# A change to a kernel

A Trainium2 kernel in raw Bass. Each change is traced through the code before it is run; then its result is given, and at the end why.

## The inputs

From the reference program:

~~~python
D_MODEL = 2048
BATCH = 1
SEQ = 256
DEPTH = 2
N_MIXERS = 2
N_MOBA = (DEPTH + 1) // 2
N_RET = DEPTH // 2
MOBA_HEAD_DIM = 128
MOBA_HEADS = D_MODEL // MOBA_HEAD_DIM
MOBA_BLOCK = 256
MOBA_TOPK = 3
MOBA_Q_CHUNK = 32
ROPE_THETA = 10000.0
RET_HEADS = max(4, D_MODEL // 256)
RET_QK_DIM = D_MODEL // RET_HEADS
RET_V_DIM = 2 * D_MODEL // RET_HEADS
RET_CHUNK = 256
GN_EPS = 1e-5
FFN_DIM = 256 * ((8 * D_MODEL // 3 + 255) // 256)
CONV_WIDTH = 3
LN_EPS = 1e-5
DEEPNORM_ALPHA = (2 * DEPTH) ** 0.25
DEEPNORM_BETA = (8 * DEPTH) ** -0.25
PAD_MULT = math.lcm(MOBA_BLOCK, RET_CHUNK, MOBA_Q_CHUNK)
kernel_name = "moba_retnet_convffn_deepnorm_hybrid"
_drawn_inputs = setup_inputs
def setup_inputs(seed: int = 0) -> dict:
    key = jax.random.key(seed)
    ks = jax.random.split(key, 14)
    D, F = D_MODEL, FFN_DIM
    nrm = lambda k, shape, scale: jax.random.normal(k, shape, jnp.float32) * scale
    return {
        "x": nrm(ks[0], (BATCH, SEQ, D), 1.0),
        "moba_wqkv": nrm(ks[1], (N_MOBA, D, 3 * D), D ** -0.5),
        "moba_wo": nrm(ks[2], (N_MOBA, D, D), D ** -0.5 * DEEPNORM_BETA),
        "ret_wq": nrm(ks[3], (N_RET, D, RET_HEADS * RET_QK_DIM), D ** -0.5),
        "ret_wk": nrm(ks[4], (N_RET, D, RET_HEADS * RET_QK_DIM), D ** -0.5),
        "ret_wv": nrm(ks[5], (N_RET, D, RET_HEADS * RET_V_DIM), D ** -0.5),
        "ret_wg": nrm(ks[6], (N_RET, D, RET_HEADS * RET_V_DIM), D ** -0.5),
        "ret_wo": nrm(ks[7], (N_RET, RET_HEADS * RET_V_DIM, D),
                      (RET_HEADS * RET_V_DIM) ** -0.5 * DEEPNORM_BETA),
        "ffn_w_in": nrm(ks[8], (DEPTH, D, 2 * F), D ** -0.5),
        "ffn_conv_w": nrm(ks[9], (DEPTH, CONV_WIDTH, 2 * F), CONV_WIDTH ** -0.5),
        "ffn_conv_b": nrm(ks[10], (DEPTH, 2 * F), 0.01),
        "ffn_w_out": nrm(ks[11], (DEPTH, F, D), F ** -0.5 * DEEPNORM_BETA),
        "ln_g": 1.0 + nrm(ks[12], (DEPTH, 2, D), 0.02),
        "ln_b": nrm(ks[13], (DEPTH, 2, D), 0.02),
    }
def setup_inputs(seed=0):
    import zlib
    import numpy as np
    out = dict(_drawn_inputs(seed))
    spreads = {}
    factors = {'ffn_conv_b': 8.0}
    for name, (base, spread) in spreads.items():
        noise = np.random.default_rng([zlib.crc32(name.encode()), seed]).standard_normal(out[name].shape)
        drawn = base * np.exp(spread * noise) if base else spread * noise
        out[name] = __import__('jax').numpy.asarray(drawn.astype(out[name].dtype))
    for name, factor in factors.items():
        out[name] = (out[name] * factor).astype(out[name].dtype)
    return out
~~~

## The kernel

This version passes the check below. Parts that the changes do not touch are left out, as marked.

~~~python
from contextlib import ExitStack
import concourse.bass as bass
import numpy as np
from concourse import mybir
F32 = mybir.dt.float32
F32R = mybir.dt.float32r
ALU = mybir.AluOpType
ACT = mybir.ActivationFunctionType
AX_X = mybir.AxisListType.X
P = 128
D = 2048
SEQ = 256
# ... lines 13 to 15 left out
COLS = 512
CK = 2
CHUNK = CK * COLS
RING = 4
HEADS = D // P
GROUP = COLS // P
# ... lines 22 to 24 left out
F = 256 * ((8 * D // 3 + 255) // 256)
FT = F // P
FSTEPS = F // COLS
NBLK = D // COLS
# ... lines 29 to 31 left out
PIECE = CK * P
# ... lines 33 to 37 left out
X_LOADS = [slice(0, 1), slice(1, CK)] + [slice(k, k + CK) for k in range(CK, KT, CK)]
STORES = [(0, slice(c, c + COLS)) for c in range(0, D, COLS)] + [
    (1, slice(c, c + COLS)) for c in range(0, D - COLS, COLS)] + [
    (1, slice(c, c + PIECE)) for c in range(D - COLS, D, PIECE)]
TOKENS, FEATURES, WIDE = (0, 0), (16, 48), (48, 0)
SLOT = CHUNK + 64
AHEAD = 4
SHORT = 2 * RING - 2
FIRST_DONE = [None, 1, 2, 3, 4]
XCH = KT // CK
RCH = 2 * D // P // CK
HCH = FT // CK
XQ, RQ = XCH // RING, RCH // RING
UNITS = 4
ITEMS = 7
PLAIN_BLOCK = HCH - 2 * UNITS
# ... lines 54 to 63 stand in the diff
TAPS = 6
PAIRED = (2, 4)
def item_of(pair, i):
    for u, at in enumerate(UNIT_AT[pair]):
        if at <= i < at + ITEMS:
            return u, i - at
    return None
def plain_of(pair, i):
    n, p = divmod(i - ITEMS * sum(at + ITEMS <= i for at in UNIT_AT[pair]), PLAIN_BLOCK)
    return n, 2 * UNITS + p
def stage_item(layer, i):
    for pair in (2 * layer, 2 * layer + 1):
        at = i - PAIR * (pair % 2)
# ... lines 77 to 80 left out
    return sum(stage_item(layer, j) is not None for j in range(i % RING, i, RING))
# ... lines 82 to 90 left out
Q_OUT0 = Q_FFN0 + 2 * FSTEPS * XQ - 1
# ... lines 92 to 95 left out
Q_OUT1 = Q_FFN1 + 2 * FSTEPS * XQ - 1
TURNS = Q_OUT1 + 2 * PQ
EARLY_FROM = [None, (Q_WO + 2 * XQ, XCH), (Q_OUT0 + PQ, PAIR_EARLY[1]), (Q_RWO + 3 * RQ, RCH - 2 * RING),
              (Q_OUT1 + PQ, PAIR_EARLY[3])]
LAST_CHUNK = [None, 2 * XCH, PAIR, RCH, PAIR - RING]
N_WO = GROUPS
N_FFN0 = N_WO + NBLK // 2
N_OUT0 = N_FFN0 + FSTEPS
# ... lines 104 to 106 left out
N_OUT1 = N_FFN1 + FSTEPS
# ... lines 108 to 112 left out
NC_RET = NC_FFN0 + FSTEPS
# ... lines 114 to 117 left out
UNIT_COLS = [(t, slice(n * COLS, (n + 1) * COLS)) for t, n in TURNED]
# ... lines 119 to 121 left out
    turn, first = EARLY_FROM[stage]
    return RING * turn + first + 3 * s + 2
def build_trunk(nc, x, x_by_feature, weights, attn_tab, causal, ident_in, ret_tab, decay_tab, conv_in, ln_g, ln_b, out):
    with ExitStack() as ctx:
        def sb(name, shape, dt=F32):
            return ctx.enter_context(nc.sbuf_tensor(name, shape, dt))
        def sem(name):
            return ctx.enter_context(nc.semaphore(name))
        sums = sb("sums", [P, UNITS, 4, CK, P])
        sums_at = nc.sbuf_base - 4 * UNITS * 4 * CK * P
# ... lines 132 to 135 left out
        raw = sb("raw", [P, RING, CK, COLS])
# ... lines 137 to 155 left out
        idle_tile = nc.alloc_sbuf_tensor_at("idle_tile", [P, 3 * P], F32R, offset=sums_at)
# ... lines 157 to 160 left out
        side_at = nc.sbuf_base - word * 2 * D
        ln_stats = sb("ln_stats", [P, TT, NBLK + 1, 6])
        def views(start, *parts):
            size = word * (2 * FT * SEQ if start == arena_at else 2 * D)
            got, at = [], 0
            for name, shape, dt in parts:
                got.append(nc.alloc_sbuf_tensor_at(name, shape, dt, offset=start + at))
                at += word * int(np.prod(shape[1:]))
            assert at <= size, (name, at)
            return got
        ln_gain, ln_bias = views(side_at, ("ln_gain", [P, D], F32), ("ln_bias", [P, D], F32))
# ... lines 172 to 179 stand in the diff
        rot_a, rot_b, decay_sb = views(side_at, ("rot_a", [P, 4, SEQ], F32), ("rot_b", [P, 4, SEQ], F32),
                                       ("decay_sb", [P, RHEADS, SEQ], F32))
        o_hi, o_lo, q_t, k_t, v_sb, arot_a, arot_b, acos, asin, mask, probs, probs_t = views(
            arena_at, ("o_hi", [P, HEADS, SEQ], F32R), ("o_lo", [P, HEADS, SEQ], F32R),
            ("q_t", [P, GROUP, SEQ], F32), ("k_t", [P, GROUP, SEQ], F32), ("v_sb", [P, TT, COLS], F32),
            ("arot_a", [P, GROUP, SEQ], F32), ("arot_b", [P, GROUP, SEQ], F32),
            ("acos", [P, SEQ], F32), ("asin", [P, SEQ], F32), ("mask", [P, P], F32),
            ("probs", [P, 2, 3 * P], F32), ("probs_t", [P, 2, 3 * P], F32))
        hid_hi, hid_lo = views(arena_at, ("hid_hi", [P, FT, SEQ], F32R), ("hid_lo", [P, FT, SEQ], F32R))
        y_hi, y_lo, qk_r, rv_hi, rv_lo, gate, gy, s_t, rcos, rsin = views(
            arena_at, ("y_hi", [P, 2 * KT, SEQ], F32R), ("y_lo", [P, 2 * KT, SEQ], F32R),
            ("qk_r", [P, 2, 2, SEQ], F32), ("rv_hi", [P, TT, COLS], F32R), ("rv_lo", [P, TT, COLS], F32R), ("gate", [P, TT, COLS], F32),
            ("gy", [P, TT, COLS], F32), ("s_t", [P, 3 * P], F32), ("rcos", [P, SEQ], F32),
            ("rsin", [P, SEQ], F32))
        s_hi, s_lo = views(side_at, ("s_hi", [P, 3 * P], F32R), ("s_lo", [P, 3 * P], F32R))
        x_t, = views(arena_at, ("x_t", [P, KT, SEQ], F32))
        def early_views(stage, hi_at, lo_at, start=arena_at):
            return [nc.alloc_sbuf_tensor_at(f"early_{n}{stage}", [P, RING, CK, COLS], F32R, offset=start + at)
# ... lines 198 to 201 left out
        acc_ab, acc_cm = [ctx.enter_context(nc.psum_tensor(n, [P, 4, COLS], F32)) for n in ("acc_ab", "acc_cm")]
        acc_a, acc_b, acc_c, mid = acc_ab[:, 0:2], acc_ab[:, 2:4], acc_cm[:, 0:2], acc_cm[:, 2:4]
        def parts(s, place):
            return [w[:, s, at:at + CHUNK].rearrange("p (k n) -> p k n", k=CK)
                    for w, at in zip((w_hi, w_lo), place)]
# ... lines 207 to 210 left out
        def merged(*slots):
            out_slots = {}
            for one in slots:
                for s, steps in one.items():
                    out_slots.setdefault(s, []).extend(steps)
            return out_slots
        x_in = [sem(f"x_in{q}") for q in range(len(X_LOADS))]
        raw_in = [sem(f"raw_in{s}") for s in range(RING)]
        tables_in = sem("tables_in")
        conv_par_in = sem("conv_par_in")
        ident_in_sem = sem("ident_in_sem")
        ret_tables_in = sem("ret_tables_in")
        ln_params_in = sem("ln_params_in")
        out_stored = sem("out_stored")
        hi_ready = sem("hi_ready")
        lo_ready = sem("lo_ready")
        products = sem("products")
        first_tile = sem("first_tile")
        a_free, b_free, c_free = sem("a_free"), sem("b_free"), sem("c_free")
        h_in = sem("h_in")
        x_turned, x_hi_done, x_ready = sem("x_turned"), sem("x_hi_done"), sem("x_ready")
        arot_part, arot_done = sem("arot_part"), sem("arot_done")
        scores, masked, maxed, neg_maxed = sem("scores"), sem("masked"), sem("maxed"), sem("neg_maxed")
        exps, inverted, normed = sem("exps"), sem("inverted"), sem("normed")
        p_turned, p_copied, o_done, o_hi_done, o_ready = (
            sem("p_turned"), sem("p_copied"), sem("o_done"), sem("o_hi_done"), sem("o_ready"))
        gate_turned = sem("gate_turned")
        conv_copied, conv_start, conv_tap, gelu_done, gated, hid_hi_done, hid_ready = (
            sem("conv_copied"), sem("conv_start"), sem("conv_tap"), sem("gelu_done"), sem("gated"), sem("hid_hi_done"),
            sem("hid_ready"))
        summed, ln_stat, ln_mean, ln_eps, ln_scale, ln_part, ln_done = (
            sem("summed"), sem("ln_stat"), sem("ln_mean"), sem("ln_eps"), sem("ln_scale"),
            sem("ln_part"), sem("ln_done"))
        rrot_part, rrot_done, rscores, decayed, y_done, gn_stat, gn_mean, gn_eps, gn_scale, gn_done = (
            sem("rrot_part"), sem("rrot_done"), sem("rscores"), sem("decayed"), sem("y_done"),
            sem("gn_stat"), sem("gn_mean"), sem("gn_eps"), sem("gn_scale"), sem("gn_done"))
        y_gated, y_turned, y_hi_done, y_ready = (
            sem("y_gated"), sem("y_turned"), sem("y_hi_done"), sem("y_ready"))
        half0_in, half0_hi, half0_ready = sem("half0_in"), sem("half0_hi"), sem("half0_ready")
        half1_in, half1_hi, half1_ready = sem("half1_in"), sem("half1_hi"), sem("half1_ready")
        tile0_hi, tile0_ready = sem("tile0_hi"), sem("tile0_ready")
        rv_rounded, s_rounded, s_ready = sem("rv_rounded"), sem("s_rounded"), sem("s_ready")
# ... lines 253 to 259 stand in the diff
        def store(engine, i):
            t, cols = STORES[i]
            engine.wait_ge(ln_done, NORMS * 3 + i + 1)
            engine.dma_start(out[t * P:(t + 1) * P, cols], h[:, t, cols]).then_inc(out_stored, 16)
        @block.sync
        def _(sp):
            def load(s, chunk):
                sp.dma_start(raw[:, s], weights[chunk]).then_inc(raw_in[s], 16)
            def load_x(q):
                sp.dma_start(x_t[:, X_LOADS[q]], x_by_feature[:, X_LOADS[q]]).then_inc(x_in[q], 16)
            def load_half(s, k, signal):
                sp.dma_start(raw[:, s, k], weights[s, :, k]).then_inc(signal, 16)
            load_half(0, 0, half0_in)
            load_half(0, 1, raw_in[0])
            load_x(2)
            load_half(1, 0, half1_in)
            load_half(1, 1, raw_in[1])
            for s in range(2, RING):
                load_x(1 + s)
                load(s, s)
            for q in range(1 + RING, len(X_LOADS)):
                load_x(q)
            def load_turns(first, turns):
                with sp.Fori(0, turns) as i:
                    for s in range(RING):
# ... lines 285 to 293 stand in the diff
                for i in range(RING * turns):
# ... lines 295 to 307 stand in the diff
                sp.wait_ge(lo_ready, RING * Q_RET - RING + s + 1)
                sp.sem_inc(raw_in[s], 16 * skipped(0, RING * (2 * PQ + 1) + s))
                load(s, RING * Q_RET + s)
            load_turns(Q_RET, Q_OUT1 - 1 - Q_RET)
            load_pairs(1, Q_OUT1, 2 * PQ)
            for i in range(0, len(STORES), 2):
                store(sp, i)
        @block.tensor
        def _(pe):
            def multiply_tile(acc, t, weight_parts, xh, xl, kt, first, cols=slice(0, COLS), bank=None):
                o = acc[:, t if bank is None else bank, 0:cols.stop - cols.start]
                c = slice(t * P, (t + 1) * P)
                wh, wl = [w[:, :, cols] for w in weight_parts]
                for k in range(CK):
                    pe.matmul(o, xh[:, kt + k, c], wh[:, k], start=first and k == 0, stop=False,
                              skip_group_check=True)
                    pe.matmul(o, xh[:, kt + k, c], wl[:, k], start=False, stop=False, skip_group_check=True)
                    done = pe.matmul(o, xl[:, kt + k, c], wh[:, k], start=False, stop=True,
                                     skip_group_check=True)
                return done
            def multiply_feature(acc, slot, k, xh, xl, kt, first):
                wh, wl = parts(slot, FEATURES)
                for f in range(4):
                    o = by_feature(acc)[:, f]
                    c = slice(f * P, (f + 1) * P)
                    pe.matmul(o, wh[:, k, c], xh[:, kt, :], start=first and f % 2 == 0, stop=False,
                              skip_group_check=True)
                    pe.matmul(o, wh[:, k, c], xl[:, kt, :], start=False, stop=False, skip_group_check=True)
                    last = pe.matmul(o, wl[:, k, c], xh[:, kt, :], start=False, stop=True, skip_group_check=True)
                return last
            def multiply(acc, count, s, xh, xl, kt, feature_major, first, counts=1):
                pe.wait_ge(lo_ready, count)
                if feature_major:
                    for k in range(CK):
                        last = multiply_feature(acc, s, k, xh, xl, kt + k, first and k == 0)
                else:
                    for t in range(TT):
                        last = multiply_tile(acc, t, parts(s, TOKENS), xh, xl, kt, first)
                last.then_inc(products, counts)
            def product(turn, chunks, acc, free, used, xh, xl, feature_major, slots={}, ready=None, at=0,
# ... lines 348 to 355 left out
                for s in range(chunks - hold):
                    if ready is not None:
                        pe.wait_ge(ready[0], ready[1](s))
                    multiply(acc, count(s), (at + s) % RING, xh, xl, CK * (first + s), feature_major,
                             first + s == 0, counts(s))
                    for step in slots.get(s, ()):
                        step()
                if hold:
                    for s in range(chunks - hold, chunks):
                        pe.wait_ge(lo_ready, count(s))
                        done = multiply_tile(acc, 0, parts((at + s) % RING, TOKENS), xh, xl, CK * s, False)
                    done.then_inc(first_tile, 1)
                    for s in range(chunks - hold, chunks):
                        multiply_tile(acc, 1, parts((at + s) % RING, TOKENS), xh, xl, CK * s,
# ... lines 370 to 372 left out
            def last_product(turn):
                eh, el = early[4]
                split = HCH - 2 * RING
                def held_chunk(s, acc, t, cols=slice(0, COLS), bank=None, first=False):
                    if s < RING:
                        weight_parts = eh[:, s], el[:, s]
                    else:
                        i = PAIR - 3 * RING + s
                        weight_parts = parts(i % RING, TOKENS)
                        pe.wait_ge(lo_ready, RING * turn + position(i, PAIR_EARLY[3]) + 1)
                    return multiply_tile(acc, t, weight_parts, hid_hi, hid_lo, CK * (split + s), first, cols, bank)
                pe.wait_ge(lo_ready, early_position(4, RING - 1) + 1)
# ... lines 385 to 390 left out
                pe.wait_ge(pair_sum, TAPS * 4 - 2)
# ... lines 392 to 398 left out
            def wide_multiply(acc, turn, s):
                pe.wait_ge(lo_ready, RING * turn + (s % RING + 1))
                wh, wl = parts(s % RING, WIDE)
                for k in range(CK):
                    for f in range(4):
# ... lines 404 to 407 left out
                        last = pe.matmul(acc[:, f, SEQ:2 * SEQ], wl[:, k, c], x_hi[:, CK * s + k, :],
                                         start=False, stop=True, skip_group_check=True)
                last.then_inc(products, 1)
# ... lines 411 to 420 left out
            def first_product():
                pe.wait_ge(idle_set, 1)
                idle_matmuls(IDLE)
                wh, wl = parts(0, FEATURES)
# ... lines 425 to 434 left out
                pe.wait_ge(lo_ready, 1)
# ... lines 436 to 440 left out
                pe.wait_ge(lo_ready, 2)
                multiply_feature(acc_a, 1, 1, x_hi, x_lo, CK + 1, False).then_inc(products, 1)
# ... lines 443 to 445 left out
            def turn_unit(stage, u):
# ... lines 447 to 450 left out
                for f in range(4):
                    last = pe.transpose(unit_bank(u)[:, f], h[:, t, n * COLS + f * P:n * COLS + (f + 1) * P],
                                        ident[:])
                last.then_inc(x_turned, 1)
            def held_units(stage):
                return {2: [lambda: turn_unit(stage, 0)], 1: [lambda: turn_unit(stage, 1)]}
            def early_product(stage, turn, used):
# ... lines 458 to 460 left out
                pe.wait_ge(lo_ready, early_position(stage, RING - 1) + 1)
# ... lines 462 to 467 left out
                for s in range(RING):
                    kt = CK * (RING + s)
                    pe.wait_ge(lo_ready, RING * turn + s + 1)
                    for t in range(TT):
                        pe.wait_ge(x_ready, PIECES * stage + 4 + s // 2 * TT + t + 1)
                        last = multiply_tile(acc_a, t, parts(s, TOKENS), x_hi, x_lo, kt, False)
                        if s == 1 and t == 0:
                            turn_unit(stage, 7)
                    last.then_inc(products, 1)
# ... lines 477 to 483 left out
            def head_turn(g, i, free=None, count=None):
# ... lines 485 to 488 left out
                for c in range(3):
                    last = pe.transpose(mid[:, 1, c * P:(c + 1) * P], probs[:, i % 2, c * P:(c + 1) * P], ident[:])
                last.then_inc(p_turned, 1)
# ... lines 492 to 524 left out
            def unit_item(pair, turn, u, m):
                i = UNIT_AT[pair][u] + m
                pe.wait_ge(lo_ready, RING * turn + i + 1)
                wh, wl = parts(i % RING, TOKENS)
# ... lines 529 to 536 left out
                else:
                    pe.wait_ge(sum_ready, UNITS * (pair // 2) + u + 1)
# ... lines 539 to 541 left out
                for k in range(CK):
                    pe.matmul(bank, xh[k], wh[:, k], start=starts and k == 0, stop=False, skip_group_check=True)
                    pe.matmul(bank, xh[k], wl[:, k], start=False, stop=False, skip_group_check=True)
                    last = pe.matmul(bank, xl[k], wh[:, k], start=False, stop=True, skip_group_check=True)
                last.then_inc(products, 1)
            def pair_product(pair, turn, n_out, nb_out, nc_out, chunks, held=None):
# ... lines 548 to 558 left out
                for i in range(chunks):
                    if item_of(pair, i) is not None:
                        u, m = item_of(pair, i)
                        if (u, m) == (0, 0):
                            pe.wait_ge(c_free, nc_out)
                            if pair:
                                pe.wait_ge(pair_sum, TAPS * pair - 2)
# ... lines 566 to 570 left out
                    if pair % 2 == 0 and n == 0:
                        pe.wait_ge(hid_ready, FSTEPS * layer + chunk // 2 + 1)
                    pe.wait_ge(lo_ready, count(i))
                    for t in range(TT):
                        last = plain_tile(i, t)
                    last.then_inc(products, counts(i))
                if held is not None:
                    for i in range(chunks, PAIR):
                        pe.wait_ge(lo_ready, count(i))
# ... lines 580 to 585 left out
            def ffn(layer, q_in, n_in, nc_in, q_out, n_out, nb_out, last):
                stage = 2 * layer + 1
                early_product(stage, q_in, n_in)
                def turn_gate():
                    pe.wait_ge(conv_copied, 2 * FSTEPS * layer + 1)
# ... lines 591 to 609 left out
            def retention_scores(hd):
                pe.wait_ge(rrot_done, 2 * hd + 2)
                for m in range(TT):
                    for d in range(2):
                        last = pe.matmul(mid[:, 0, m * SEQ:SEQ + m * P], qk_r[:, 1, d, m * P:(m + 1) * P],
                                         qk_r[:, 0, d, m * P:SEQ], start=d == 0, stop=d == 1,
                                         skip_group_check=True)
                last.then_inc(rscores, 1)
            def retention_values(hd):
                pe.wait_ge(s_ready, hd + 1)
                pe.wait_ge(a_free, N_RET + hd + 1)
                for o, c, t, first in ((1, 0, 0, True), (0, 1, 0, True), (0, 2, 1, False)):
# ... lines 622 to 624 left out
                    last = pe.matmul(mid[:, o], s_lo[:, c], rv_hi[:, t], start=False, stop=True,
                                     skip_group_check=True)
                last.then_inc(y_done, 1)
            def retention_turn(hd):
                pe.wait_ge(y_gated, hd + 1)
                o = by_feature(mid)
                for f in range(4):
                    for t in range(TT):
                        last = pe.transpose(o[:, f, t * P:(t + 1) * P], gy[:, t, f * P:(f + 1) * P], ident[:])
                last.then_inc(y_turned, 1)
# ... lines 635 to 653 left out
        def _(act):
            def copy(o, i):
                return act.activation(o, i, ACT.Copy)
            def round_chunk(turn, at, slot, place):
                act.wait_ge(raw_in[at % RING], 16 * (turn + at // RING) + 16)
                copy(parts(slot, place)[0], raw[:, at % RING]).then_inc(hi_ready, 1)
# ... lines 660 to 668 left out
            def round_early(stage, s):
                at = early_position(stage, s)
                act.wait_ge(raw_in[at % RING], 16 * (at // RING) + 16)
                copy(early[stage][0][:, s], raw[:, at % RING]).then_inc(hi_ready, 1)
# ... lines 673 to 679 left out
            def ln_slots(stage, first):
                return {first + 2 * n: [lambda n=n: load_ln_params(stage, n)] for n in range(NBLK)}
            def round_x(p):
                act.wait_ge(x_in[p + 1], 16)
                copy(x_hi[:, CK * p:CK * p + CK], x_t[:, CK * p:CK * p + CK]).then_inc(x_hi_done, 1)
            def round_unit(stage, u):
                t, n = TURNED[u]
                act.wait_ge(x_turned, NORMS * (stage - 1) + u + 1)
                copy(x_hi[:, 4 * n:4 * n + 4, t * P:(t + 1) * P], unit_bank(u)).then_inc(x_hi_done, 1)
# ... lines 689 to 703 left out
            copy(x_hi[:, 0], x_t[:, 0]).then_inc(tile0_hi, 1)
            act.wait_ge(half0_in, 16)
            copy(parts(0, FEATURES)[0][:, 0], raw[:, 0, 0]).then_inc(half0_hi, 1)
            act.wait_ge(x_in[1], 16)
            copy(x_hi[:, 1], x_t[:, 1]).then_inc(x_hi_done, 1)
            act.wait_ge(raw_in[0], 16)
            copy(parts(0, FEATURES)[0][:, 1], raw[:, 0, 1]).then_inc(hi_ready, 1)
            round_x(1)
            act.wait_ge(half1_in, 16)
            copy(parts(1, FEATURES)[0][:, 0], raw[:, 1, 0]).then_inc(half1_hi, 1)
            act.wait_ge(raw_in[1], 16)
            copy(parts(1, FEATURES)[0][:, 1], raw[:, 1, 1]).then_inc(hi_ready, 1)
# ... lines 716 to 725 left out
            def head_copy(g, i):
                act.wait_ge(p_turned, GROUP * g + i + 1)
                copy(probs_t[:, i % 2], mid[:, 1, 0:3 * P]).then_inc(p_copied, 1)
            def values_copy(dst, acc, free):
                copy(dst[:], acc).then_inc(free, 1)
            def head_round(g, i):
                hd = GROUP * g + i
                act.wait_ge(o_done, hd + 1)
                copy(o_hi[:, bass.ds(hd, 1), :], mid[:, 1:2, 0:SEQ]).then_inc(o_hi_done, 1)
# ... lines 735 to 753 left out
            def load_residual():
                for n in range(NBLK):
                    c = slice(n * COLS, (n + 1) * COLS)
                    act.dma_start(h[:, :, c], x[:, c].rearrange("(t p) n -> p t n", p=P)).then_inc(h_in, 16)
            stream(Q_ATTN, XCH, behind=merged(x_slots(), {1: [load_tables]}), place=FEATURES, then=FEATURES)
# ... lines 759 to 765 left out
            stream(Q_WO + XQ, XCH, ln_slots(1, 0))
            stream(Q_WO + 2 * XQ, 2 * XCH - RING, behind=early_slots(1, 0), early_at=EARLY_FROM[1][1])
            def conv_first_part(acc):
                copy(conv_u[:], acc[:, :, 0:SEQ]).then_inc(conv_copied, 1)
# ... lines 770 to 776 left out
            def ffn(layer, q_in, n_in, nc_in, q_out, last):
# ... lines 778 to 781 left out
                def gate_feature():
                    act.wait_ge(gate_turned, layer + 1)
                    copy(conv_u[:], by_feature(acc_b)).then_inc(a_free, 1)
                def gate_start(i):
                    conv_last_tap(layer, 4 * i, a_free, n_in + i, conv_g)
                def gelu(i):
                    act.wait_ge(conv_tap, 16 * (FSTEPS * layer + i) + 8)
# ... lines 789 to 791 left out
                def round_hidden(i):
                    act.wait_ge(gated, FSTEPS * layer + i + 1)
                    copy(hid_hi[:, bass.ds(4 * i, 4), :], conv_v[:]).then_inc(hid_hi_done, 1)
# ... lines 795 to 802 left out
                stream(q_in + 1 + XQ, XCH, merged(behind_value(0), {
                    XCH - 1: [lambda: conv_first_part(acc_ab)]}), place=WIDE, then=WIDE)
                with act.Fori(0, FSTEPS - 2) as i:
                    turn = q_in + 1 + 2 * XQ + 2 * XQ * i
                    stream(turn, XCH, value_block(i + 1), place=WIDE, then=WIDE)
                    stream(turn + XQ, XCH, merged(behind_value(i + 1), {
                        XCH - 1: [lambda: conv_first_part(acc_ab)]}), place=WIDE, then=WIDE)
                stream(q_out - XQ, XCH, value_block(FSTEPS - 1), place=WIDE, then=TOKENS)
                def round_sums(u):
                    act.wait_ge(sum_done, 4 * UNITS * layer + 4 * UNITS)
                    copy(sum_parts[:, u, :, 0], sums[:, u].rearrange("p j k n -> p (j k) n")).then_inc(sum_hi_done, 1)
                def round_item(pair, u, m):
# ... lines 815 to 825 stand in the diff
                        act.wait_ge(products, RING * turn + position(s, early_at) + 1)
                        for step in slots.get(s, ()):
                            step()
                        at = position(s + RING, early_at)
                        item = stage_item(layer, PAIR * (pair % 2) + at)
                        if item is not None:
                            round_item(pair + (at >= PAIR), *item)
                        else:
                            one = PAIR * (pair % 2) + at
                            act.wait_ge(raw_in[one % RING], 16 * (q_out + one // RING + 1 - skipped(layer, one)))
                            copy(parts(s % RING, TOKENS)[0], raw[:, one % RING]).then_inc(hi_ready, 1)
                        for step in behind.get(s, ()):
                            step()
                def round_pair_early(stage, s):
                    at = early_position(stage, s)
                    one = at - RING * q_out
                    act.wait_ge(raw_in[at % RING], 16 * (q_out + one // RING + 1 - skipped(layer, one)))
                    copy(early[stage][0][:, s], raw[:, at % RING]).then_inc(hi_ready, 1)
                def pair_early_slots(stage):
                    return {EARLY_FROM[stage][1] + 2 * s + 1 - RING: [lambda s=s: round_pair_early(stage, s)]
                            for s in range(RING)}
                def copy_p1():
                    copy(pair_p1[:], acc_c[:, 0]).then_inc(p1_copied, 1)
                first, second, stage = 2 * layer, 2 * layer + 1, 2 * layer + 2
# ... lines 850 to 856 stand in the diff
                act.dma_start(rcos[:], ret_tab[0]).then_inc(ret_tables_in, 16)
                act.dma_start(rsin[:], ret_tab[1]).then_inc(ret_tables_in, 16)
                act.dma_start(decay_sb[:], decay_tab.rearrange("h p n -> p h n")).then_inc(ret_tables_in, 16)
            def make_gate():
                act.activation(gate[:], acc_c, ACT.Silu).then_inc(c_free, 1)
            def round_y(hd):
                act.wait_ge(y_turned, hd + 1)
                copy(y_hi[:, bass.ds(4 * hd, 4), :], by_feature(mid)).then_inc(y_hi_done, 1)
            def round_scores(hd):
                act.wait_ge(decayed, TT * hd + TT)
                copy(s_hi[:], s_t[:]).then_inc(s_rounded, 1)
# ... lines 868 to 876 left out
            stream(Q_RET_LOOP + 2 * XQ, XCH, merged(tail, {XCH - 1: [values]}), then=FEATURES)
            with act.Fori(0, RHEADS - 2) as hd:
                tail = retention_head(hd + 1)
                stream(Q_RET_LOOP + 5 * XQ + 3 * XQ * hd, XCH, merged(tail, {XCH - 1: [values]}), then=FEATURES)
            tail = retention_head(RHEADS - 1)
            stream(Q_RWO, RCH, tail)
            stream(Q_RWO + RQ, RCH, ln_slots(3, 0))
# ... lines 884 to 890 left out
        def _(pool):
# ... lines 892 to 913 left out
        def _(dve):
            def split_chunk(turn, at, slot, place):
                dve.wait_ge(hi_ready, RING * turn + at + 1)
                wh, wl = parts(slot, place)
                dve.tensor_tensor(wl, raw[:, at % RING], wh.bitcast(F32), ALU.subtract).then_inc(lo_ready, 1)
# ... lines 919 to 927 left out
            def split_early(stage, s):
                at = early_position(stage, s)
                dve.wait_ge(hi_ready, at + 1)
                eh, el = early[stage]
                dve.tensor_tensor(el[:, s], raw[:, at % RING], eh[:, s].bitcast(F32),
                                  ALU.subtract).then_inc(lo_ready, 1)
# ... lines 934 to 936 left out
            def low_x(p):
                dve.wait_ge(x_hi_done, p + 1)
                c = slice(CK * p, CK * p + CK)
                dve.tensor_tensor(x_lo[:, c], x_t[:, c], x_hi[:, c].bitcast(F32),
                                  ALU.subtract).then_inc(x_ready, 1)
            def low_unit(stage, u):
# ... lines 943 to 945 left out
                dve.tensor_tensor(x_lo[:, k, c], unit_bank(u), x_hi[:, k, c].bitcast(F32),
                                  ALU.subtract).then_inc(x_ready, 1)
            def low_part(o, a, hi, signal):
                dve.tensor_tensor(o, a, hi.bitcast(F32), ALU.subtract).then_inc(signal, 1)
            wh, wl = parts(0, FEATURES)
# ... lines 951 to 956 left out
            dve.wait_ge(hi_ready, 1)
            low_part(wl[:, 1], raw[:, 0, 1], wh[:, 1], lo_ready)
            low_x(1)
            wh, wl = parts(1, FEATURES)
            dve.wait_ge(half1_hi, 1)
            low_part(wl[:, 0], raw[:, 1, 0], wh[:, 0], half1_ready)
            dve.wait_ge(hi_ready, 2)
# ... lines 964 to 999 left out
            def head_low(g, i):
                hd = GROUP * g + i
                dve.wait_ge(o_hi_done, hd + 1)
                dve.tensor_tensor(o_lo[:, bass.ds(hd, 1), :], mid[:, 1:2, 0:SEQ],
                                  o_hi[:, bass.ds(hd, 1), :].bitcast(F32), ALU.subtract).then_inc(o_ready, 1)
# ... lines 1005 to 1019 left out
            def residual(stage, n, acc, free, used):
# ... lines 1021 to 1027 left out
                for t in range(TT):
                    dve.bn_stats(ln_stats[:, t, bass.ds(n, 1), :].rearrange("p a s -> p (a s)"),
                                 h[:, t, bass.ds(COLS * n, COLS)]).then_inc(ln_stat, 1)
            def last_residual(stage, t, done, count, wait=True):
                c = slice(D - COLS, D)
                dve.wait_ge(done, count)
                if stage in PAIRED:
                    dve.wait_ge(pair_sum, TAPS * stage)
# ... lines 1036 to 1048 left out
            def center(stage, i, t, c):
                dve.scalar_tensor_tensor(out=h[:, t, c], in0=h[:, t, c], scalar=ln_mv[:, t, 0:1],
                                         in1=ln_gain[:, c], op0=ALU.subtract, op1=ALU.mult).then_inc(ln_part, 1)
# ... lines 1052 to 1096 left out
            def last_layer_norm(stage):
# ... lines 1098 to 1104 left out
                last = slice(D - COLS, D)
                def half_residual(n, done, count):
                    c = slice(D - COLS + n * COLS // 2, D - COLS + (n + 1) * COLS // 2)
                    dve.wait_ge(done, count)
                    dve.tensor_tensor(h[:, 1, c], h[:, 1, c], acc_c[:, n, 0:COLS // 2], ALU.add).then_inc(half_summed, 1)
# ... lines 1110 to 1115 left out
                dve.tensor_tensor(h[:, 1, last], h[:, 1, last], acc_b[:, 1], ALU.add).then_inc(b_free, 1)
# ... lines 1117 to 1152 left out
            def ffn(layer, q_in, n_in, nc_in, q_out, n_out, nb_out, last):
                def gate_taps(i):
                    conv_taps(layer, 2 * (FSTEPS * layer + i), 4 * i, conv_g)
                def value_taps(i):
                    n = FSTEPS * layer + i
# ... lines 1158 to 1161 left out
                def low_hidden(i):
                    n = FSTEPS * layer + i
                    dve.wait_ge(hid_hi_done, n + 1)
                    c = bass.ds(4 * i, 4)
                    dve.tensor_tensor(hid_lo[:, c, :], conv_v[:], hid_hi[:, c, :].bitcast(F32),
                                      ALU.subtract).then_inc(hid_ready, 1)
                def token_sum(i, j):
                    n = 4 * UNITS * layer + 4 * i
# ... lines 1170 to 1174 left out
                    a11, a12 = conv_v[:, 0:CK, 0:P], conv_v[:, CK:2 * CK, 0:P]
                    a21, a22 = conv_v[:, 0:CK, P:SEQ], conv_v[:, CK:2 * CK, P:SEQ]
                    if j == S1:
                        one(S1, a21, a22, ALU.add)
                    elif j == S3:
                        one(S3, a11, a21, ALU.subtract)
                    elif j == S2:
                        dve.wait_ge(sum_done, n + S1 + 1)
                        one(S2, done(S1), a11, ALU.subtract)
                    else:
                        dve.wait_ge(sum_done, n + S2 + 1)
                        one(S4, a12, done(S2), ALU.subtract)
                def token_sums(i):
                    return {3 + j: [lambda j=j: token_sum(i, j)] for j in range(4)}
                def gate_sum(i):
                    return {XCH - 1: [lambda: conv_sum(acc_ab, 2 * (FSTEPS * layer + i), a_free)]}
                def value_block(i):
                    return {1: [lambda: gate_taps(i)],
                            XCH - 1: [lambda: conv_sum(acc_cm, 2 * (FSTEPS * layer + i) + 1, c_free)]}
# ... lines 1194 to 1196 left out
                stream(q_in + 1, XCH, {2: [lambda: gate_taps(0)], XCH - 1: [
                    lambda: conv_sum(acc_cm, 2 * FSTEPS * layer + 1, c_free)]}, place=WIDE, then=WIDE)
                stream(q_in + 1 + XQ, XCH, merged(behind_value(0), gate_sum(1)), token_sums(0), place=WIDE, then=WIDE)
                with dve.Fori(0, UNITS - 1) as i:
                    turn = q_in + 1 + 2 * XQ + 2 * XQ * i
                    stream(turn, XCH, value_block(i + 1), place=WIDE, then=WIDE)
                    stream(turn + XQ, XCH, merged(behind_value(i + 1), gate_sum(i + 2)), token_sums(i + 1), place=WIDE,
                           then=WIDE)
                with dve.Fori(0, FSTEPS - 1 - UNITS) as i:
                    turn = q_in + 1 + 2 * XQ * UNITS + 2 * XQ * i
                    stream(turn, XCH, value_block(i + UNITS), place=WIDE, then=WIDE)
                    stream(turn + XQ, XCH, merged(behind_value(i + UNITS), gate_sum(i + UNITS + 1)), place=WIDE,
                           then=WIDE)
                stream(q_out - XQ, XCH, value_block(FSTEPS - 1), place=WIDE, then=TOKENS)
                stage = 2 * layer + 2
                def low_sums(u):
# ... lines 1213 to 1247 stand in the diff
                def twice(a):
                    return a.unsqueeze(1).broadcast_to([P, 2, COLS])
                def block(pair, n):
                    n += 2 * (pair % 2)
                    return slice(n * COLS, (n + 1) * COLS)
                def add_first_block(pair):
                    scaled_sum(h[:, 0, block(pair, 0)], acc_a[:, 0], pair_sum)
                    scaled_sum(h[:, 1, block(pair, 0)], acc_a[:, 1], a_free)
                def add_p5_p6_p1(pair):
                    scaled_sum(h[:, :, block(pair, 1)], twice(acc_c[:, 1]), pair_sum)
                    dve.wait_ge(p1_copied, pair + 1)
                    dve.tensor_tensor(pair_u2[:], pair_p1[:], mid[:, 0], ALU.add).then_inc(pair_sum, 1)
                    dve.wait_ge(pair_sum, TAPS * pair + 1)
                    c = block(pair, 0)
                    dve.tensor_tensor(h[:, 0, c], h[:, 0, c], pair_p1[:], ALU.add).then_inc(summed, 1)
                def add_p7(pair):
                    dve.wait_ge(pair_sum, TAPS * pair + 3)
                    dve.tensor_tensor(pair_u3[:], pair_u2[:], mid[:, 1], ALU.add).then_inc(pair_sum, 1)
                    c = block(pair, 1)
                    dve.tensor_tensor(h[:, 0, c], h[:, 0, c], pair_u2[:], ALU.add).then_inc(pair_sum, 1)
                    both = h[:, 1, block(pair, 0).start:c.stop].rearrange("p (b n) -> p b n", n=COLS)
                    dve.wait_ge(pair_sum, TAPS * pair + 4)
                    dve.wait_ge(a_free, n_out + 1 + pair % 2)
                    dve.tensor_tensor(both, both, twice(pair_u3[:]), ALU.add).then_inc(pair_sum, 1)
                def block_stats(t, n, done, count):
                    dve.wait_ge(done, count)
                    dve.bn_stats(ln_stats[:, t, n], h[:, t, n * COLS:(n + 1) * COLS]).then_inc(ln_stat, 1)
                def first_stats(pair):
                    n = 2 * (pair % 2)
                    block_stats(0, n, summed, NBLK * (stage - 1) + n + 1)
                    block_stats(1, n, pair_sum, TAPS * pair + TAPS)
                def add_second_block():
                    c = slice(COLS, 2 * COLS)
                    dve.tensor_tensor(h[:, 0, c], h[:, 0, c], acc_b[:, 0], ALU.add).then_inc(summed, 1)
                    dve.wait_ge(pair_sum, TAPS * first + TAPS)
# ... lines 1283 to 1285 left out
                def assembled(pair):
                    after = UNIT_AFTER[pair]
                    return {after: [lambda: add_first_block(pair)], after + 1: [lambda: add_p5_p6_p1(pair)],
                            after + 2: [lambda: add_p7(pair)], after + 3: [lambda: first_stats(pair)]}
                def pair_stream(pair, turn, chunks, slots, behind):
                    early_at = PAIR_EARLY[pair]
                    for s in range(chunks):
                        dve.wait_ge(products, RING * turn + position(s, early_at) + 1)
                        for step in slots.get(s, ()):
                            step()
                        at = position(s + RING, early_at)
                        item = stage_item(layer, PAIR * (pair % 2) + at)
                        if item is not None:
                            later = at >= PAIR
# ... lines 1300 to 1302 left out
                        for step in behind.get(s, ()):
                            step()
                first, second = 2 * layer, 2 * layer + 1
                pair_stream(first, q_out, PAIR, merged(behind_value(FSTEPS - 1), assembled(first), {
                    PAIR - 1: [add_second_block]}), {4 + u: [lambda u=u: low_sums(u)] for u in range(UNITS)})
                pair_stream(second, q_out + PQ, LAST_CHUNK[stage] - RING, assembled(second), early_slots(stage, 0))
# ... lines 1309 to 1313 left out
            def rotate_qk(hd):
# ... lines 1315 to 1325 left out
                dve.tensor_tensor(qk_r[:, :, 0], a[:, :, 0], b[:, :, 1], ALU.subtract).then_inc(rrot_done, 1)
# ... lines 1327 to 1335 left out
            def low_values(hd):
                dve.wait_ge(rv_rounded, hd + 1)
                dve.tensor_tensor(rv_lo[:], acc_a, rv_hi[:].bitcast(F32), ALU.subtract).then_inc(a_free, 1)
            def low_scores(hd):
                dve.wait_ge(s_rounded, hd + 1)
                dve.tensor_tensor(s_lo[:], s_t[:], s_hi[:].bitcast(F32), ALU.subtract).then_inc(s_ready, 1)
# ... lines 1342 to 1349 left out
            def group_norm(hd):
                dve.wait_ge(gn_scale, hd + 1)
                for t in range(TT):
                    dve.tensor_scalar(gy[:, t], mid[:, 1 - t, :], gn_mv[:, t, 0:1], gn_rstd[:, t:t + 1],
                                      ALU.subtract, ALU.mult).then_inc(gn_done, 1)
# ... lines 1355 to 1358 left out
            def low_y(hd):
                dve.wait_ge(y_hi_done, hd + 1)
                c = bass.ds(4 * hd, 4)
                dve.tensor_tensor(y_lo[:, c, :], by_feature(mid), y_hi[:, c, :].bitcast(F32),
                                  ALU.subtract).then_inc(y_ready, 1)
# ... lines 1364 to 1390 left out
def weight_stream(inp):
# ... lines 1392 to 1401 left out
        got, at = np.concatenate(blocks, axis=0), EARLY_FROM[stage][1] - LAST_CHUNK[stage]
# ... lines 1403 to 1411 left out
        for pair in (2 * layer, 2 * layer + 1):
# ... lines 1413 to 1431 left out
    first, second = paired(w_out[1], 1)
# ... lines 1433 to 1470 left out
~~~

## The check

Each version is built for the chip and then run in the instruction-level simulator with its race detector on. The run must end, and the outputs must be finite and agree with the reference within bounds. A version can fail by a data race, a semaphore race, a deadlock, NaN or inf, wrong values, a read of memory that it has not written, or a refusal by the build. The simulator fills memory that was never written with NaN and refuses most reads of bytes that still belong to an earlier tile.

## Change 1, to the kernel above

~~~diff
--- before.py
+++ after.py
@@ -54,10 +54,10 @@
 PLAIN = 2 * PLAIN_BLOCK
 PAIR = PLAIN + ITEMS * UNITS
 PQ = PAIR // RING
-LEAD = [[12, 16, 20, 24], [4, 8, 12, 16], [12, 16, 20, 24], [2, 6, 10, 14]]
+LEAD = [[12, 16, 20, 24], [4, 8, 12, 16], [12, 16, 20, 24], [3, 7, 11, 15]]
 UNIT_AT = [[at + ITEMS * u for u, at in enumerate(lead)] for lead in LEAD]
 UNIT_AFTER = [at[-1] + ITEMS - 1 for at in UNIT_AT]
-PAIR_EARLY = [None, PAIR - 10, None, PAIR - RING - 10]
+PAIR_EARLY = [None, PAIR - 10, None, PAIR - RING - 9]
 B11, B12, B22, B21 = range(4)
 T1, T3, T2, T4 = range(4)
 S1, S3, S2, S4 = range(4)
@@ -172,8 +172,8 @@
         conv_u, conv_g, conv_v = views(side_at, ("conv_u", [P, 4, SEQ], F32), ("conv_g", [P, 4, SEQ], F32),
                                        ("conv_v", [P, 4, SEQ], F32))
         gate_tok = nc.alloc_sbuf_tensor_at("gate_tok", [P, TT, COLS], F32, offset=side_at + 2 * word * 4 * SEQ)
-        pair_raw, = views(side_at, ("pair_raw", [P, 4, CK, COLS], F32))
-        pair_t = nc.alloc_sbuf_tensor_at("pair_t", [P, 4, CK, COLS], F32, offset=sums_at)
+        unit_raw = [nc.alloc_sbuf_tensor_at(f"unit_raw{i}", [P, 4, CK, COLS], F32, offset=at)
+                    for i, at in enumerate((side_at, sums_at))]
         pair_p1, pair_u2, pair_u3 = [nc.alloc_sbuf_tensor_at(f"pair_{n}", [P, COLS], F32, offset=sums_at + 4 * COLS * i)
                                      for i, n in enumerate(("p1", "u2", "u3"))]
         sum_parts = nc.alloc_sbuf_tensor_at("sum_parts", [P, UNITS, 4 * CK, 2, P], F32R, offset=x_parts_at)
@@ -253,7 +253,7 @@
         half_set, idle_set = sem("half_set"), sem("idle_set")
         first_half, half_summed = sem("first_half"), sem("half_summed")
         second_long = sem("second_long")
-        pair_in = [sem(f"pair_in{b}") for b in range(4)]
+        pair_in = [[sem(f"pair_in{i}_{b}") for b in range(4)] for i in range(2)]
         sum_done, sum_hi_done, sum_ready = sem("sum_done"), sem("sum_hi_done"), sem("sum_ready")
         t_ready, p1_copied, pair_sum = sem("t_ready"), sem("p1_copied"), sem("pair_sum")
         block = ctx.enter_context(nc.Block())
@@ -285,9 +285,9 @@
                         sp.wait_ge(lo_ready, RING * first + RING * i + (s + 1))
                         sp.dma_start(raw[:, s], weights[bass.ds(RING * first + RING * i + (RING + s), 1)].rearrange(
                             "a p k n -> p (a k) n")).then_inc(raw_in[s], 16)
-            def load_unit(base, at):
-                for b in (B11, B12, B21, B22):
-                    sp.dma_start(pair_raw[:, b], weights[base + at + b]).then_inc(pair_in[b], 16)
+            def load_unit(base, u, at):
+                for b in (B11, B21, B12, B22):
+                    sp.dma_start(unit_raw[u % 2][:, b], weights[base + at + b]).then_inc(pair_in[u % 2][b], 16)
             def load_pairs(layer, q_out, turns):
                 base = RING * q_out
                 unit_at = UNIT_AT[2 * layer] + [PAIR + at for at in UNIT_AT[2 * layer + 1]]
@@ -295,13 +295,17 @@
                     if stage_item(layer, i) is None:
                         sp.wait_ge(lo_ready, base + loaded_before(layer, i) + 1)
                         load(i % RING, base + i)
-                    if i == unit_at[0] - 1:
-                        sp.wait_ge(hid_ready, FSTEPS * (layer + 1))
-                        load_unit(base, unit_at[0])
-                    for last, at in zip(unit_at, unit_at[1:]):
-                        if i == at - 1:
-                            sp.wait_ge(lo_ready, base + last + T4 + 1)
-                            load_unit(base, at)
+                    if i + 1 in unit_at:
+                        u = unit_at.index(i + 1)
+                        if u == 0:
+                            sp.wait_ge(hid_ready, FSTEPS * (layer + 1))
+                        elif u == 1:
+                            sp.wait_ge(sum_ready, UNITS * (layer + 1))
+                        else:
+                            sp.wait_ge(lo_ready, base + unit_at[u - 2] + ITEMS)
+                        if u == UNITS + 1:
+                            sp.wait_ge(pair_sum, TAPS * (2 * layer + 1))
+                        load_unit(base, u, i + 1)
             load_turns(0, Q_OUT0 - 1)
             load_pairs(0, Q_OUT0, 2 * PQ + 1)
             for s in range(RING):
@@ -815,11 +819,12 @@
                     wh = parts((UNIT_AT[pair][u] + m) % RING, TOKENS)[0]
                     if m < 3:
                         b = (B11, B21, B22)[m]
-                        act.wait_ge(pair_in[b], 16 * (UNITS * pair + u + 1))
-                        copy(wh, pair_raw[:, b]).then_inc(hi_ready, 1)
+                        act.wait_ge(pair_in[u % 2][b], 16 * ((UNITS * pair + u) // 2 + 1))
+                        copy(wh, unit_raw[u % 2][:, b]).then_inc(hi_ready, 1)
                     else:
                         act.wait_ge(t_ready, 4 * (UNITS * pair + u) + m - 2)
-                        copy(wh, pair_t[:, m - 3]).then_inc(hi_ready, 1)
+                        b = (B11, B12, B22, B21)[m - 3]
+                        copy(wh, unit_raw[u % 2][:, b]).then_inc(hi_ready, 1)
                 def pair_stream(pair, turn, chunks, slots, behind):
                     early_at = PAIR_EARLY[pair]
                     for s in range(chunks):
@@ -850,7 +855,7 @@
                 pair_stream(first, q_out, PAIR, merged(behind_value(FSTEPS - 1), {UNIT_AFTER[first]: [copy_p1]}),
                             {3 + u: [lambda u=u: round_sums(u)] for u in range(UNITS)})
                 pair_stream(second, q_out + PQ, LAST_CHUNK[stage] - RING,
-                            merged({UNIT_AFTER[second]: [copy_p1]}, ln_slots(stage, UNIT_AT[second][-1] + T4 + 1)),
+                            merged({UNIT_AFTER[second]: [copy_p1]}, ln_slots(stage, UNIT_AT[second][2] + ITEMS)),
                             pair_early_slots(stage))
             ffn(0, Q_FFN0, N_FFN0, NC_FFN0, Q_OUT0, False)
             def load_ret_tables():
@@ -1213,35 +1218,36 @@
                     dve.wait_ge(sum_hi_done, UNITS * layer + u + 1)
                     dve.tensor_tensor(sum_parts[:, u, :, 1], sums[:, u].rearrange("p j k n -> p (j k) n"),
                                       sum_parts[:, u, :, 0].bitcast(F32), ALU.subtract).then_inc(sum_ready, 1)
-                def weight_sum(pair, u, t):
-                    n, at = UNITS * pair + u, 16 * (UNITS * pair + u + 1)
+                def weight_sum(pair, turn, u, t):
+                    n, at = UNITS * pair + u, 16 * ((UNITS * pair + u) // 2 + 1)
+                    base = RING * turn + UNIT_AT[pair][u]
+                    whole = unit_raw[u % 2]
                     if t == T1:
-                        if u == 0:
-                            dve.wait_ge(sum_ready, UNITS * (layer + 1))
-                            if pair:
-                                dve.wait_ge(pair_sum, TAPS * pair)
-                        dve.wait_ge(pair_in[B11], at)
-                        dve.wait_ge(pair_in[B12], at)
-                        a, b = pair_raw[:, B12], pair_raw[:, B11]
+                        dve.wait_ge(lo_ready, base + 1)
+                        dve.wait_ge(pair_in[u % 2][B12], at)
+                        o, a, b = B11, B12, B11
                     elif t == T3:
-                        dve.wait_ge(pair_in[B22], at)
-                        a, b = pair_raw[:, B22], pair_raw[:, B12]
+                        dve.wait_ge(t_ready, 4 * n + T1 + 1)
+                        dve.wait_ge(pair_in[u % 2][B22], at)
+                        o, a, b = B12, B22, B12
                     elif t == T2:
-                        dve.wait_ge(t_ready, 4 * n + T1 + 1)
-                        a, b = pair_raw[:, B22], pair_t[:, T1]
+                        dve.wait_ge(lo_ready, base + 3)
+                        dve.wait_ge(t_ready, 4 * n + T3 + 1)
+                        o, a, b = B22, B22, B11
                     else:
-                        dve.wait_ge(pair_in[B21], at)
                         dve.wait_ge(t_ready, 4 * n + T2 + 1)
-                        a, b = pair_raw[:, B21], pair_t[:, T2]
-                    dve.tensor_tensor(pair_t[:, t], a, b, ALU.subtract).then_inc(t_ready, 1)
+                        o, a, b = B21, B21, B22
+                    dve.tensor_tensor(whole[:, o], whole[:, a], whole[:, b], ALU.subtract).then_inc(t_ready, 1)
                 def split_item(pair, turn, u, m):
                     i = UNIT_AT[pair][u] + m
-                    if m < 4:
-                        weight_sum(pair, u, m)
-                    whole = pair_raw[:, (B11, B21, B22)[m]] if m < 3 else pair_t[:, m - 3]
+                    if m == 2:
+                        weight_sum(pair, turn, u, T3)
                     wh, wl = parts(i % RING, TOKENS)
                     dve.wait_ge(hi_ready, RING * turn + i + 1)
-                    dve.tensor_tensor(wl, whole, wh.bitcast(F32), ALU.subtract).then_inc(lo_ready, 1)
+                    dve.tensor_tensor(wl, unit_raw[u % 2][:, (B11, B21, B22, B11, B12, B22, B21)[m]], wh.bitcast(F32),
+                                      ALU.subtract).then_inc(lo_ready, 1)
+                    for t in {1: [T1], 3: [T2], 4: [T4]}.get(m, ()):
+                        weight_sum(pair, turn, u, t)
                 def scaled_sum(o, acc, signal):
                     dve.scalar_tensor_tensor(out=o, in0=o, scalar=ALPHA, in1=acc, op0=ALU.mult,
                                              op1=ALU.add).then_inc(signal, 1)
~~~

### Trace

**Step 1. Hunks in order.**
- `LEAD[3]` becomes [3,7,11,15] and `PAIR_EARLY[3]` becomes `PAIR - RING - 9`.
- `pair_raw` (side_at) and `pair_t` (sums_at) become `unit_raw[0]` and `unit_raw[1]` in the same two places.
- `pair_in` goes from 4 to 8 semaphores.
- `load_unit` takes `u`; the SP waits before each unit load are new.
- ACT `round_item` reads `unit_raw[u % 2]`, the sums included.
- `ln_slots` starts at `UNIT_AT[second][2] + ITEMS`.
- DVE `weight_sum` works in place and `split_item` runs it at other points; the old `sum_ready` and `pair_sum` waits leave the DVE.

**Step 2. Constants.** F = 5632, HCH = 22, PLAIN_BLOCK = 14, PAIR = 56, PQ = 14. UNIT_AT is [12,23,34,45], [4,15,26,37], [12,23,34,45], [3,14,25,36]; UNIT_AFTER[3] = 42. PAIR_EARLY[3] = 43, so early positions are 45, 48, 51, 54. Normal indices 43..51 must fill 43,44,46,47,49,50,52,53,55: nine, matching the 9. The last item, 42, lies below 43, so item index equals position. Early ACT slots are 40, 42, 44, 46, all under the 48 chunks streamed.

**Step 3. Does the shifted lead break blocks?** Fifteen plain chunks now precede unit 3, so block 1 of pair 3 starts at i = 35, before the unit rather than at 42. Pair 1, with lead 16, already has that form. `last_product` takes indices 48..51 plus four early chunks; the other 48 are 28 items and 20 plain, independent of the lead. Item 0 of pair 3 sits at 59, handled at s = 55 of the first stream through `pair + (at >= PAIR)` on ACT. The matching DVE call is left out.

**Step 4. Space and overlays.** A unit buffer is 4·2·512·4 = 16 KiB. Side holds 2·D·4 = 16 KiB and `sums` 4·4·2·128·4 = 16 KiB. Both fit. `pair_p1` and `pair_u2` cover B11 of `unit_raw[1]`, and `pair_u3` covers half of B12. These need Step 8.

**Step 5. In-place algebra.** Old: T1 = B12−B11, T3 = B22−B12, T2 = B22−T1, T4 = B21−T2. New: T1 goes into B11 from (B12,B11); T3 into B12 from (B22,B12); T2 into B22 from (B22,B11), where B11 now holds T1; T4 into B21 from (B21,B22), where B22 holds T2. Issue order is T1 after m=1, T3 before split 2, T2 after m=3, T4 after m=4, so `t_ready` counts 4n+1..4n+4 in order T1,T3,T2,T4. ACT m=3..6 waits for 4n+1..4n+4 and reads B11,B12,B22,B21. The values agree.

**Step 6. Are originals read before being overwritten?** T1 writes B11 after `lo_ready, base + 1`, which is split 0; that split waited for ACT's copy through `hi_ready`. T3 writes B12, whose only earlier reader is T1, and waits `4 * n + T1 + 1`. T2 writes B22 after `base + 3` (split 2, hence ACT's copy) and `T3 + 1`. T4 has no `lo_ready` wait of its own, but T2's wait for base+3 on the same engine covers split 1, the last use of the original B21. T2's completion is also awaited. Each output coincides exactly with an input, element for element, not with a shifted one. Same-engine reads of fresh results all have a `t_ready` wait, which the Trainium skill's VectorE page requires.
Could splits 3..6 on DVE read a sum early? Each follows ACT's copy, which waited for that very sum.

**Step 7. Do ACT and DVE block each other?** ACT m=3 needs T1, issued after split 1. DVE split 3 needs that copy; T2 follows. ACT m=4 needs T3, issued before split 2. ACT m=5 needs T2 and split 5 comes after it; ACT m=6 needs T4, issued after split 4. No cycle. `base + 1` and `base + 3` are counts from splits already issued.

**Step 8. Reloads.** Layer 0 unit starts: 12,23,34,45,60,71,82,93.
- u=0, at i=11: `hid_ready` 11, the last conv read, as before.
- u=1, at i=22: `sum_ready` 4, so `sums` has been read by both engines. The sums are split at DVE slots 4..7, needing only 8 products; SP has loaded far past them.
- u=2: `lo_ready` base+12+7, the split of item 6 of unit 0. Every read precedes it.
- u=5, at i=70: base+45+7, plus `pair_sum` 6. `pair_u3`'s last read is the sixth increment and `pair_u2`'s the fifth. The read of `pair_p1` increments `summed` instead. Is it ordered? It is issued on DVE before the operations raising pair_sum to 4, 5 and 6, and the skill's PSUM page calls the VectorE queue strict FIFO. The sixth increment comes four operations later. Ordered, though by engine order rather than by its own count.
- u=7: unit 5's last item; `copy_p1` of pair 1 is later, at slot 43.

Layer 1 uses `pair_sum` 18, reached at DVE slot 53 of the first stream, while SP waits only at i=69. No cycle.

**Step 9. `copy_p1` over unit_raw[1].** At slot 51 ACT has waited for products up to item 51, and PE waited for that item's `lo_ready`. All unit 3 reads are complete. Pair 3 is alike at 42. Unit 4, loaded meanwhile, is in side.

**Step 10. Semaphore values.** Unit n targets 16·(n//2+1): n=0,1 give 16; 2,3 give 32; 4 gives 48; 8 gives 80. Per-buffer loads match, since 4·pair is even. Each new load follows consumption of the previous one, so two DMAs never share a semaphore in flight. B12 is awaited by T1, B22 by T3 and ACT, B21 by ACT and passed to DVE by `hi_ready`.

**Step 11. LN parameters on side.** Pair 1 slots are 33,35,37,39; unit 2 ends at item 32. Slot 33 means 34 products, hence all splits of unit 2; unit 3 is in sums_at. Pair 3: slots 32..38 after item 31. Side has no later unit. The body of `load_ln_params` is left out.

**Step 12. Early[4].** Its placement is left out. First early slot 40 against last item 42 keeps the old distance (39 against 41), and the sums_at lifetime relative to it is unchanged. Nothing printed shows a conflict.

**Step 13. Weighing.** No fault was found. The riskiest new access is the DMA of unit 5 over `pair_p1`, closed by `sp.wait_ge(pair_sum, TAPS * (2 * layer + 1))` with DVE order. Residual risk lies in the left-out lines and in how the detector treats that `summed` read. The forecast is a pass.

Verdict before the run: it passes the check (chance of passing: 83 in 100).

### Result

The version passed the check. It also gave the right result on a Trainium2 chip.

## Why change 1 passed

A near version failed with a semaphore race:

~~~text
SemaphoreRace: SP (I-201) increments semaphore 189:pair_in0 from 16 to 32 and is not ordered after Activation (I-9197)'s wait for it >= 16, which can be met by SP (I-188) (incremented it to 16) and also by this update: on hardware the wait may pass after either.
~~~

From that version to this one:

~~~diff
--- before.py
+++ after.py
@@ -254,5 +254,5 @@
         first_half, half_summed = sem("first_half"), sem("half_summed")
         second_long = sem("second_long")
-        pair_in = [sem(f"pair_in{b}") for b in range(4)]
+        pair_in = [[sem(f"pair_in{i}_{b}") for b in range(4)] for i in range(2)]
         sum_done, sum_hi_done, sum_ready = sem("sum_done"), sem("sum_hi_done"), sem("sum_ready")
         t_ready, p1_copied, pair_sum = sem("t_ready"), sem("p1_copied"), sem("pair_sum")
@@ -288,5 +288,5 @@
             def load_unit(base, u, at):
                 for b in (B11, B21, B12, B22):
-                    sp.dma_start(unit_raw[u % 2][:, b], weights[base + at + b]).then_inc(pair_in[b], 16)
+                    sp.dma_start(unit_raw[u % 2][:, b], weights[base + at + b]).then_inc(pair_in[u % 2][b], 16)
             def load_pairs(layer, q_out, turns):
                 base = RING * q_out
@@ -820,5 +820,5 @@
                     if m < 3:
                         b = (B11, B21, B22)[m]
-                        act.wait_ge(pair_in[b], 16 * (UNITS * pair + u + 1))
+                        act.wait_ge(pair_in[u % 2][b], 16 * ((UNITS * pair + u) // 2 + 1))
                         copy(wh, unit_raw[u % 2][:, b]).then_inc(hi_ready, 1)
                     else:
@@ -1220,14 +1220,14 @@
                                       sum_parts[:, u, :, 0].bitcast(F32), ALU.subtract).then_inc(sum_ready, 1)
                 def weight_sum(pair, turn, u, t):
-                    n, at = UNITS * pair + u, 16 * (UNITS * pair + u + 1)
+                    n, at = UNITS * pair + u, 16 * ((UNITS * pair + u) // 2 + 1)
                     base = RING * turn + UNIT_AT[pair][u]
                     whole = unit_raw[u % 2]
                     if t == T1:
                         dve.wait_ge(lo_ready, base + 1)
-                        dve.wait_ge(pair_in[B12], at)
+                        dve.wait_ge(pair_in[u % 2][B12], at)
                         o, a, b = B11, B12, B11
                     elif t == T3:
                         dve.wait_ge(t_ready, 4 * n + T1 + 1)
-                        dve.wait_ge(pair_in[B22], at)
+                        dve.wait_ge(pair_in[u % 2][B22], at)
                         o, a, b = B12, B22, B12
                     elif t == T2:
~~~

The change lets SP load unit 1 while unit 0 may still be unread: at u = 1 it waits only for `sum_ready, UNITS * (layer + 1)`, not for unit 0's items. In the near version both units raise the same `pair_in[b]`. Its message shows this: SP (I-201) takes `pair_in0` from 16 to 32 with no order after Activation (I-9197)'s wait for 16, which I-188's increment was meant to meet. The targets there were `16 * (UNITS * pair + u + 1)`.

Here `.then_inc(pair_in[u % 2][b], 16)` gives each buffer its own four semaphores, and the targets count loads per buffer, `16 * ((UNITS * pair + u) // 2 + 1)`: 16, 16, 32, 32, and so on. A buffer is reloaded within a layer only after `lo_ready, base + unit_at[u - 2] + ITEMS`, the last split of its former unit, which comes after every wait on that unit's semaphores.

The deciding rule is the one behind the message: an increment that a wait did not count must be ordered after that wait or after the increments that the wait counted. The DMA page's advice of one semaphore per in-flight slot meets it between buffers, because two DMAs in flight on one semaphore can mix their partial increments. The old kernel could share because it loaded a unit only after `base + last + T4 + 1`, past the previous unit's DMA waits.

The trace in hindsight. The forecast was right. Step 10 decided it: it recounted 16, 32, 48 and 80 and tied each reload to the consumption of that buffer's former load. Its conclusions hold, but Step 1 is loose where it calls the SP waits before each unit load new: the `hid_ready` wait before unit 0 was already there, as Step 8 says. Steps 3, 11 and 12 leaned on left-out lines (the DVE item call, `load_ln_params`, the placement of `early[4]`). Step 8 ordered the last read of `pair_p1` before unit 5's DMA by engine order. The pass reports no race there, and the chip result was right; which order the detector used is not shown.

To carry over. When a single staging buffer becomes two so that a DMA can be issued before the previous one is consumed, check that each increment a wait does not count is ordered after that wait or after the increments it counts, which a completion semaphore per buffer gives between the buffers. Check also that targets count the loads on their semaphore, and that each reload is ordered after the reads of its former load.
